# A change to a kernel

A Trainium2 kernel in raw Bass. Each change is traced through the code before it is run; then its result is given, and at the end why.

## The inputs

From the reference program:

~~~python
D_MODEL = 1024
BATCH = 1
SEQ = 512
DEPTH = 1
D_FF = 2816
FOX_HEADS = 8
FOX_HEAD_DIM = 64
FOX_WIDTH = FOX_HEADS * FOX_HEAD_DIM
Q_BLOCK = 128
GLA_HEADS = 4
GLA_DK = 64
GLA_DV = 128
GLA_KEY_WIDTH = GLA_HEADS * GLA_DK
GLA_VAL_WIDTH = GLA_HEADS * GLA_DV
GLA_GATE_RANK = 16
GLA_TAU = 16.0
GLA_CHUNK = 64
NORM_EPS = 1e-6
IN_SPLITS = [FOX_WIDTH, FOX_WIDTH, FOX_WIDTH, FOX_HEADS,
             GLA_KEY_WIDTH, GLA_KEY_WIDTH, GLA_VAL_WIDTH, GLA_GATE_RANK, GLA_VAL_WIDTH,
             D_MODEL, D_MODEL]
D_IN = sum(IN_SPLITS)
IN_OFFSETS = [sum(IN_SPLITS[:i + 1]) for i in range(len(IN_SPLITS) - 1)]
kernel_name = "hybrid_fox_gla_gated_macaron"
_drawn_inputs = setup_inputs
def setup_inputs(seed: int = 0) -> dict:
    key = jax.random.key(seed)
    ks = jax.random.split(key, 24)
    L = DEPTH
    def w(k, shape, fan_in):
        return jax.random.normal(k, shape, jnp.float32) * fan_in ** -0.5
    def gain(k, n):
        return 1.0 + 0.05 * jax.random.normal(k, (L, n), jnp.float32)
    return {
        "x": jax.random.normal(ks[0], (BATCH, SEQ, D_MODEL), jnp.float32),
        "ffn1_pre_g": gain(ks[1], D_MODEL),
        "ffn1_w_gate": w(ks[2], (L, D_MODEL, D_FF), D_MODEL),
        "ffn1_w_up": w(ks[3], (L, D_MODEL, D_FF), D_MODEL),
        "ffn1_w_down": w(ks[4], (L, D_FF, D_MODEL), D_FF),
        "ffn1_post_g": gain(ks[5], D_MODEL),
        "mix_pre_g": gain(ks[6], D_MODEL),
        "w_in": w(ks[7], (L, D_MODEL, D_IN), D_MODEL),
        "b_forget": 0.1 * jax.random.normal(ks[8], (L, FOX_HEADS), jnp.float32),
        "w_alpha_up": w(ks[9], (L, GLA_GATE_RANK, GLA_KEY_WIDTH), GLA_GATE_RANK),
        "b_alpha": 0.1 * jax.random.normal(ks[10], (L, GLA_KEY_WIDTH), jnp.float32),
        "gla_norm_g": gain(ks[11], GLA_VAL_WIDTH),
        "w_branch_fox": w(ks[12], (L, FOX_WIDTH, D_MODEL), FOX_WIDTH),
        "w_branch_gla": w(ks[13], (L, GLA_VAL_WIDTH, D_MODEL), GLA_VAL_WIDTH),
        "w_out": w(ks[14], (L, D_MODEL, D_MODEL), D_MODEL),
        "mix_post_g": gain(ks[15], D_MODEL),
        "ffn2_pre_g": gain(ks[16], D_MODEL),
        "ffn2_w_gate": w(ks[17], (L, D_MODEL, D_FF), D_MODEL),
        "ffn2_w_up": w(ks[18], (L, D_MODEL, D_FF), D_MODEL),
        "ffn2_w_down": w(ks[19], (L, D_FF, D_MODEL), D_FF),
        "ffn2_post_g": gain(ks[20], D_MODEL),
    }
def setup_inputs(seed=0):
    import zlib
    import numpy as np
    out = dict(_drawn_inputs(seed))
    spreads = {}
    factors = {'ffn2_post_g': 3.743}
    for name, (base, spread) in spreads.items():
        noise = np.random.default_rng([zlib.crc32(name.encode()), seed]).standard_normal(out[name].shape)
        drawn = base * np.exp(spread * noise) if base else spread * noise
        out[name] = __import__('jax').numpy.asarray(drawn.astype(out[name].dtype))
    for name, factor in factors.items():
        out[name] = (out[name] * factor).astype(out[name].dtype)
    return out
~~~

## The kernel

This version passes the check below. Parts that the changes do not touch are left out, as marked.

~~~python
from contextlib import ExitStack
import concourse.bass as bass
from concourse import mybir
F32 = mybir.dt.float32
F32R = mybir.dt.float32r
ACT = mybir.ActivationFunctionType
ALU = mybir.AluOpType
AX = mybir.AxisListType
P = 128
N = 512
D = 1024
FF = 2816
KD, KF, TT = D // P, FF // P, N // P
HALF = D // 2
# ... lines 15 to 17 left out
FOX_H, FOX_D = 8, 64
GLA_H, GLA_DK, GLA_DV, CHUNK = 4, 64, 128, 64
RANK, TAU = 16, 16.0
NCH = N // CHUNK
widths = [FOX_H * FOX_D] * 3 + [FOX_H, GLA_H * GLA_DK, GLA_H * GLA_DK, GLA_H * GLA_DV, RANK, GLA_H * GLA_DV, D, D]
(C_FQ, C_FK, C_FV, C_FL, C_GQ, C_GK, C_GV, C_AL, C_GR, C_GF, C_GG) = [sum(widths[:i]) for i in range(11)]
SMALL = 48
ALR = 32
# ... lines 26 to 38 stand in the diff
    return 16 * (u // SLOTS + 1)
A_FFN1, A_OUT, A_FFN2 = 0, KF, KF + KD
PAIRS = 2
def macaron_layer(nc, x, g1pre, w1g, w1u, w1d, g1post, gmpre, w_in, b_forget, w_alpha, b_alpha,
                  gla_g, w_bf, w_bg, w_out, gmpost, g2pre, w2g, w2u, w2d, g2post, out):
    with ExitStack() as ctx:
        def sb(name, shape, dt=F32):
            return ctx.enter_context(nc.sbuf_tensor(name, shape, dt))
        def sem(name):
            return ctx.enter_context(nc.semaphore(name))
# ... lines 49 to 54 left out
        u_hi = sb("u_hi", [P, KD, N], F32R)
        u_lo = sb("u_lo", [P, KD, N], F32R)
        arena = sb("arena", [P, KF, N])
        og_hi = sb("og_hi", [P, GLA_H, N], F32R)
        og_lo = sb("og_lo", [P, GLA_H, N], F32R)
        of_hi, of_lo = a_hi, a_lo
        scr = sb("scr", [P, 7 * 1024])
# ... lines 62 to 66 left out
        g_post = scr[:, 6144:7168]
        probs = scr[:, 0:1024].rearrange("p (b n) -> p b n", b=2)
        probsT = scr[:, 1024:2048].rearrange("p (b n) -> p b n", b=2)
        intra = scr[:, 2048:3072].rearrange("p (b t c) -> p b t c", b=2, t=TT)
        state = scr[:, 3072:4096].rearrange("p (n v) -> p n v", n=NCH)
# ... lines 72 to 77 stand in the diff
        sig = scr[:, 0:2048].rearrange("p (b n) -> p b n", b=4)
        part = scr[:, 2048:4096].rearrange("p (b n) -> p b n", b=4)
        kst_tok = arena[:, T_KST:T_KST + 2, :].rearrange("p a n -> p (a n)").rearrange("p (t f) -> p t f", t=TT)
        c_parts = sb("c_parts", [CROWS, N], F32R)
        c_neg = sb("c_neg", [CROWS, N], F32R)
        head_sel = sb("head_sel", [CROWS, FOX_H, 2], F32R)
        ident_r = sb("ident_r", [P, P], F32R)
        causal = sb("causal", [P, P], F32R)
        ident = sb("ident", [P, P])
# ... lines 87 to 89 left out
        eps_t = sb("eps_t", [P, 1])
        bias_small = sb("bias_small", [SMALL, 1])
        bias_alpha = sb("bias_alpha", [P, 2])
        gn = sb("gn", [P, GLA_H])
# ... lines 94 to 99 left out
        neg_max = sb("neg_max", [P, 32])
# ... lines 101 to 103 left out
        bank = ctx.enter_context(nc.psum_tensor("bank", [P, 8, HALF], F32))
# ... lines 105 to 107 left out
        g_pre_in, g_post_in, w_al_in = sem("g_pre_in"), sem("g_post_in"), sem("w_al_in")
        second_in = [sem("second_in0"), sem("second_in1")]
        hi_ready, lo_ready, unit_used = sem("hi_ready"), sem("lo_ready"), sem("unit_used")
# ... lines 111 to 114 left out
        pre_ms, pre_ve, pre_rstd = sem("pre_ms"), sem("pre_ve"), sem("pre_rstd")
        normed_ready, uT_ready, uT_hi, uT_lo = sem("normed_ready"), sem("uT_ready"), sem("uT_hi"), sem("uT_lo")
        consts, const_step = sem("consts"), sem("const_step")
        evac = sem("evac")
        z_ready, z_out = sem("z_ready"), sem("z_out")
        f_act, f_dve, c_ready, bias_set = sem("f_act"), sem("f_dve"), sem("c_ready"), sem("bias_set")
        a_act, a_dve = sem("a_act"), sem("a_dve")
        scores_ready, max_ready, exp_done = sem("scores_ready"), sem("max_ready"), sem("exp_done")
        rinv_ready, probs_ready, pt_ready, pt_copied, pv_done = (
            sem("rinv_ready"), sem("probs_ready"), sem("pt_ready"), sem("pt_copied"), sem("pv_done"))
        fox_hi, fox_lo = sem("fox_hi"), sem("fox_lo")
        kst_ready, kst_copied = sem("kst_ready"), sem("kst_copied")
        attn_ready, attn_copied, attn_masked = sem("attn_ready"), sem("attn_copied"), sem("attn_masked")
        intra_zeroed = sem("intra_zeroed")
# ... lines 129 to 135 stand in the diff
        steps = [(hh, qb) for hh in range(FOX_H) for qb in range(TT)]
        NS = len(steps)
        gla_steps = [("kst", 0), ("kst", 1)]
        for j in range(2):
            gla_steps += [("attn", 2 * j), ("attn", 2 * j + 1), ("kv", 2 * j), ("kv", 2 * j + 1),
# ... lines 141 to 147 stand in the diff
            return bank[:, 2 * t:2 * t + 2, :]
        def uT_psum(t):
# ... lines 150 to 157 stand in the diff
                plain[first + m] = col + m * P
        def kmajor(w, cols):
            return w[:, cols].rearrange("(k p) c -> p k c", p=P)
        block = ctx.enter_context(nc.Block())
        @block.sync
        def _(sp):
            def free(u, i=0):
                sp.wait_ge(lo_ready, i + (u - SLOTS + 1))
            def load(u, src, dst=None, i=0):
                free(u, i)
                dst = raw[:, slot(u), :] if dst is None else dst
                sp.dma_start(dst, src).then_inc(raw_in[slot(u)], 16)
# ... lines 170 to 187 left out
            free(U_SMALL)
            st = raw[:, slot(U_SMALL), 0:KD * SMALL].rearrange("p (k c) -> p k c", k=KD)
            sp.dma_start(st[:, :, 0:FOX_H], kmajor(w_in, slice(C_FL, C_FL + FOX_H))).then_inc(raw_in[slot(U_SMALL)], 16)
            sp.dma_start(st[:, :, ALR:ALR + RANK], kmajor(w_in, slice(C_AL, C_AL + RANK))).then_inc(second_in[0], 16)
            for u in range(U_FK, U_GATE):
                if u == U_FK + 3:
                    sp.wait_ge(y_scaled, TT)
                    sp.dma_start(w_al[ALR:ALR + RANK, :], w_alpha).then_inc(w_al_in, 16)
# ... lines 196 to 202 stand in the diff
            with sp.Fori(0, KD // 4) as i:
                for m in range(4):
                    u = U_GATE + 3 * m
                    col = i * 4 * P + m * P
                    load(u, kmajor(w_in, bass.ds(col + C_GF, P)), tiles(u), i * 12)
                    load(u + 1, kmajor(w_in, bass.ds(col + C_GG, P)), tiles(u + 1), i * 12)
                    free(u + 2, i * 12)
                    sp.nop(nofuse=True)
                    sp.dma_start(tiles(u + 2)[:, 0:4, :], kmajor(w_bf, bass.ds(col, P))).then_inc(raw_in[slot(u + 2)], 16)
                    sp.dma_start(tiles(u + 2)[:, 4:8, :], kmajor(w_bg, bass.ds(col, P))).then_inc(second_in[m % 2], 16)
# ... lines 213 to 226 left out
        def _(act):
# ... lines 228 to 233 left out
            def split(u, i=0, per=0, second=None):
                act.wait_ge(raw_in[slot(u)], i * (16 * per // SLOTS) + arrivals(u))
                if second is not None:
                    act.wait_ge(*second)
                if not isinstance(i, int) or u + per * i >= SLOTS:
                    act.wait_ge(unit_used, i * per + (u - SLOTS + 1))
                nc.scalar.activation(w_hi[:, slot(u), :], raw[:, slot(u), :], ACT.Copy).then_inc(hi_ready, 1)
# ... lines 241 to 314 left out
            split(0)
            uT_evac(2, 2)
            split(1)
            uT_evac(3, 3)
            split(2)
            split(3)
# ... lines 321 to 340 stand in the diff
                    nc.scalar.activation(fsum[0:FOX_H, :], small[0:FOX_H, :], ACT.Abs).then_inc(f_act, 1)
                    act.wait_ge(f_act, 1)
                    nc.scalar.activation(fsum[0:FOX_H, :], fsum[0:FOX_H, :], ACT.Exp, scale=-1.0).then_inc(f_act, 1)
                    act.wait_ge(f_act, 2)
                    nc.scalar.activation(fsum[0:FOX_H, :], fsum[0:FOX_H, :], ACT.Ln, bias=1.0).then_inc(f_act, 1)
                if s == 3:
                    for j in range(2):
                        act.wait_ge(z_ready, j + 1)
                        nc.scalar.activation(ga[:, j, :], bank[:, 6 + j, :], ACT.Identity,
                                             bias=bias_alpha[:, j:j + 1]).then_inc(z_out, 1)
                if s == 4:
                    act.wait_ge(z_out, 2)
                    nc.scalar.activation(gb, ga, ACT.Abs).then_inc(a_act, 1)
                    act.wait_ge(a_act, 1)
                    nc.scalar.activation(gb, gb, ACT.Exp, scale=-1.0).then_inc(a_act, 1)
                    act.wait_ge(a_act, 2)
                    nc.scalar.activation(gb, gb, ACT.Ln, bias=1.0).then_inc(a_act, 1)
                if s == 5:
                    act.wait_ge(a_dve, 2)
                    nc.scalar.activation(ga, gb, ACT.Exp, scale=1.0 / TAU).then_inc(a_act, 1)
                if s == 6:
# ... lines 362 to 379 stand in the diff
                    s = sl - 1
                    kend = (steps[s][1] + 1) * P
# ... lines 382 to 395 stand in the diff
                            nc.scalar.activation(kst_tok[:, 2 * i:2 * i + 2, :].rearrange("p t f -> p (t f)"),
                                                 gbank(i), ACT.Copy).then_inc(kst_copied, 1)
                    if kind == "attn":
                        act.wait_ge(attn_ready, n + 1)
# ... lines 400 to 406 stand in the diff
                    if kind == "o":
# ... lines 408 to 431 stand in the diff
                        v = U_GATE + 3 * m + j
                        if j < 2:
                            act.wait_ge(unit_used, i * 12 + (v + 1))
                            nc.scalar.activation(sig[:, 2 * (m % 2) + j, :], bank[:, 4 * ((m + 1) % 2) + j, :],
                                                 ACT.Sigmoid).then_inc(gate_sig, 1)
                        k = 3 * m + j + 4
                        mm = k // 3
                        second = (second_in[mm % 2], i * 32 + 16 * (mm // 2 + 1 + (mm + 1) % 2)) if k % 3 == 2 else None
                        split(v + 4, i, 12, second)
            act.wait_ge(unit_used, U_OUT)
            for k in range(4):
                act.wait_ge(merged, GLA_H + k + 1)
                split_a(U_OUT + k, arena[:, k, :])
            act.wait_ge(merged, GLA_H + KD)
# ... lines 446 to 452 left out
        def _(dve):
            V = nc.vector
            def split(u, i=0, per=0):
                dve.wait_ge(hi_ready, i * per + (u + 1))
                V.tensor_tensor(w_lo[:, slot(u), :], raw[:, slot(u), :], w_hi[:, slot(u), :].bitcast(F32),
                                ALU.subtract).then_inc(lo_ready, 1)
# ... lines 459 to 540 left out
            V.tensor_copy(head_sel[:, :, :].rearrange("p h o -> p (h o)"), arena[0:CROWS, 1, 0:2 * FOX_H]).then_inc(consts, 1)
# ... lines 542 to 547 left out
            split(0)
            uT_rest(2, 2)
            split(1)
            uT_rest(3, 3)
            split(2)
# ... lines 553 to 559 stand in the diff
                    V.scalar_tensor_tensor(fsum[0:FOX_H, :], small[0:FOX_H, :], 0.0, fsum[0:FOX_H, :],
                                           ALU.min, ALU.subtract).then_inc(f_dve, 1)
                    dve.wait_ge(f_dve, 1)
                    V.tensor_tensor_scan(cum[0:FOX_H, :], ones[0:FOX_H, 0:1].to_broadcast([FOX_H, N]), fsum[0:FOX_H, :],
                                         0.0, ALU.mult, ALU.add).then_inc(f_dve, 1)
                    dve.wait_ge(f_dve, 2)
                    for r in (0, 64):
                        last = V.tensor_copy(c_parts[r:r + FOX_H, :], cum[0:FOX_H, :])
                    last.then_inc(f_dve, 1)
                    dve.wait_ge(f_dve, 3)
                    for r in (32, 96):
                        last = V.tensor_tensor(c_parts[r:r + FOX_H, :], cum[0:FOX_H, :], c_parts[0:FOX_H, :].bitcast(F32),
                                               ALU.subtract)
                    last.then_inc(f_dve, 1)
                    dve.wait_ge(f_dve, 4)
                    V.tensor_scalar(c_neg[:, :], c_parts[:, :].bitcast(F32), -1.0, None, ALU.mult).then_inc(c_ready, 1)
                if s == 4:
                    dve.wait_ge(a_act, 3)
                    V.scalar_tensor_tensor(ga, ga, 0.0, gb, ALU.min, ALU.subtract).then_inc(a_dve, 1)
                    dve.wait_ge(a_dve, 1)
                    for j in range(2):
                        for n in range(NCH):
                            cols = slice(n * CHUNK, (n + 1) * CHUNK)
                            last = V.tensor_tensor_scan(gb[:, j, cols], ones[:, 0:1].to_broadcast([P, CHUNK]), ga[:, j, cols],
                                                        0.0, ALU.mult, ALU.add)
                    last.then_inc(a_dve, 1)
                if s == 5:
                    dve.wait_ge(a_dve, 2)
                    for j in range(2):
                        bj = gb[:, j, :].rearrange("p (n c) -> p n c", n=NCH)
                        last = V.tensor_tensor(arena[:, T_KST + j, :].rearrange("p (n c) -> p n c", n=NCH),
                                               bj[:, :, CHUNK - 1:CHUNK].to_broadcast([P, NCH, CHUNK]), bj, ALU.subtract)
                    last.then_inc(a_dve, 1)
# ... lines 593 to 615 stand in the diff
                    kend = (steps[s][1] + 1) * P
                    dve.wait_ge(exp_done, s + 1)
                    V.reciprocal(rinv[:, s:s + 1], rowsum[:, s:s + 1]).then_inc(rinv_ready, 1)
                    dve.wait_ge(rinv_ready, s + 1)
                    V.tensor_scalar(probs[:, s % 2, 0:kend], probs[:, s % 2, 0:kend], rinv[:, s:s + 1], None,
                                    ALU.mult).then_inc(probs_ready, 1)
# ... lines 622 to 638 stand in the diff
                                dve.wait_ge(state_ready, j * (NCH - 1) + c)
                                V.scalar_tensor_tensor(state[:, c + 1, :], state[:, c, :], decay[:, j, c:c + 1],
# ... lines 641 to 658 stand in the diff
                    v = U_GATE + 3 * m
                    split(v + 4, i, 12)
                    split(v + 5, i, 12)
                    dve.wait_ge(gate_sig, i * 8 + (2 * m + 2))
                    dve.wait_ge(unit_used, i * 12 + (v + 3))
                    V.tensor_tensor(part[:, s0:s0 + 2, :], sig[:, s0:s0 + 2, :], bank[:, b0 + 2:b0 + 4, :],
                                    ALU.mult).then_inc(gate_mul, 1)
                    dve.wait_ge(gate_mul, i * 4 + (m + 1))
                    V.tensor_tensor(arena[:, bass.ds(i * 4 + m, 1), :], part[:, s0:s0 + 1, :], part[:, s0 + 1:s0 + 2, :],
                                    ALU.add).then_inc(merged, 1)
                    split(v + 6, i, 12)
            for k in range(4):
                dve.wait_ge(merged, GLA_H + k + 1)
                split_a(A_OUT + k, U_OUT + k, arena[:, k, :])
            dve.wait_ge(merged, GLA_H + KD)
            for k in range(4, KD):
                split(U_OUT + k)
                split_a(A_OUT + k, U_OUT + k, arena[:, k, :])
            boundary(2, U_FFN2)
            ffn(U_FFN2, 1, A_FFN2)
            boundary(3, None)
        @block.tensor
        def _(pe):
# ... lines 682 to 690 stand in the diff
                    mm(dst, w_hi[:, slot(u), w], rhs_lo[:, k - k0, :], start=False, stop=False)
                    last = mm(dst, w_lo[:, slot(u), w], rhs_hi[:, k - k0, :], start=False, stop=k == k1)
                return last
            def token_product(u, t, first, final):
                s, toks = slot(u), slice(t * P, (t + 1) * P)
                for a, w in ((a_hi, w_hi), (a_hi, w_lo), (a_lo, w_hi)):
                    for c in range(2):
                        last = mm(bank[:, 2 * t + c, :], a[:, s, toks], w[:, s, c * HALF:(c + 1) * HALF],
                                  start=first and a is a_hi and w is w_hi, stop=final and a is a_lo)
                return last
            def transposes(q, t):
                pe.wait_ge(normed_ready, q + 1)
                for k in range(KD):
                    last = nc.tensor.transpose(bank[:, 2 * t + k // 4, (k % 4) * P:(k % 4 + 1) * P],
# ... lines 705 to 723 left out
            def ffn(u0, layer, a0, b):
# ... lines 725 to 732 left out
                def down(k, i=0, first=False):
                    weights(ud + k, i, 4)
                    pe.wait_ge(a_lo_ready, i * 4 + (a0 + k + 1))
                    for n, t in enumerate((0, 2, 3, 1)):
                        if first and t < 2:
                            pe.wait_ge(hidden_ready, PAIRS + layer * KF + KF - 1 + t)
                        last = token_product(ud + k, t, first, False)
                    last.then_inc(unit_used, 1)
# ... lines 741 to 745 left out
                down(16)
                down(17)
                last_units(b, ud + 18, a0 + 18)
            pe.wait_ge(consts, 1)
            for t in range(TT):
# ... lines 751 to 758 stand in the diff
                    pe.wait_ge(evac, bank_evac[v])
                if v in (U_FQ + 1, U_FQ + 2):
                    pe.wait_ge(z_out, v - U_FQ)
                if s == 0:
                    sm = slot(v)
                    for k in range(KD):
                        w = slice(k * SMALL, (k + 1) * SMALL)
                        mm(bank[0:SMALL, 0, :], w_hi[:, sm, w], u_hi[:, k, :], start=k == 0, stop=False)
                        mm(bank[0:SMALL, 0, :], w_hi[:, sm, w], u_lo[:, k, :], start=False, stop=False)
                        last = mm(bank[0:SMALL, 0, :], w_lo[:, sm, w], u_hi[:, k, :], start=False, stop=k == KD - 1)
# ... lines 769 to 781 stand in the diff
                last.then_inc(unit_used, 1)
                if s == 2:
                    pe.wait_ge(evac, 1)
                    pe.wait_ge(w_al_in, 16)
# ... lines 786 to 802 stand in the diff
                    crows = slice(rows.start, rows.start + 32 + FOX_H)
# ... lines 804 to 837 stand in the diff
                                c = (t % 2) * 2 * P + j * P
                                last = nc.tensor.transpose(dst[:, c:c + P], arena[:, T_KST + j, t * P:(t + 1) * P], ident[:, :])
                        last.then_inc(kst_ready, 1)
                    if kind == "attn":
                        rows = slice(64 * (n % 2), 64 * (n % 2) + 64)
                        for t in range(TT):
                            toks = slice(t * P, (t + 1) * P)
                            last = mm(dst[:, toks], arena[rows, T_GK + n // 2, toks], arena[rows, T_GQ + n // 2, toks],
                                      start=True, stop=True)
                        last.then_inc(attn_ready, 1)
                    if kind == "kv":
                        j, part_n = n // 2, n % 2
                        pe.wait_ge(kst_copied, 2)
                        for c in range(part_n, NCH - 1, 2):
                            rows = slice(CHUNK * part_n, CHUNK * part_n + CHUNK)
                            for e in range(2):
                                hh = 2 * j + e
# ... lines 855 to 857 left out
                        last.then_inc(kv_ready, 1)
                    if kind == "o":
# ... lines 860 to 862 left out
                        for t in range(TT):
                            mm(dst[:, t * P:(t + 1) * P], arena[:, T_GV + t, n * GLA_DV:(n + 1) * GLA_DV],
                               intra[:, n % 2, t, :], start=True, stop=False)
                            for c in (2 * t, 2 * t + 1):
                                if c:
                                    cols = slice(c * CHUNK, (c + 1) * CHUNK)
                                    last = mm(dst[:, cols], state[rows_k, c, :], arena[rows_k, T_GQ + n // 2, cols],
                                              start=False, stop=c % 2 == 1)
                        last.then_inc(o_ready, 1)
# ... lines 872 to 891 stand in the diff
                for t in (2, 3, 0, 1):
                    if k == 0:
                        pe.wait_ge(merged, GLA_H + (KD - 1 if t >= 2 else KD))
                    last = token_product(U_OUT + k, t, k == 0, False)
                last.then_inc(unit_used, 1)
            last_units(2, U_OUT + 4, A_OUT + 4)
            ffn(U_FFN2, 1, A_FFN2, 3)
        @block.gpsimd
        def _(pool):
# ... lines 901 to 904 left out
            G.memset(ident[:, :], 0.0).then_inc(const_step, 1)
# ... lines 906 to 938 left out
            for n in range(GLA_H):
                pool.wait_ge(attn_copied, 2 * n + 2)
                for c in range(2):
                    rows = slice(c * CHUNK, (c + 1) * CHUNK)
                    blk = intra[rows, n % 2, :, rows]
                    G.affine_select(out=blk, in_=blk, compare_op=ALU.is_ge, fill=0.0, base=0,
                                    pattern=[[0, TT], [1, CHUNK]], channel_multiplier=-1).then_inc(attn_masked, 1)
            pool.wait_ge(on_ready, GLA_H)
            G.dma_start(g_pre, gain(g2pre)).then_inc(g_pre_in, 16)
            G.dma_start(g_post, gain(gmpost)).then_inc(g_post_in, 16)
            for t in range(TT):
                post(TT + t, False)
                pre(2 * TT + t)
            pool.wait_ge(y_scaled, 2 * TT)
            G.dma_start(g_post, gain(g2post)).then_inc(g_post_in, 16)
            for t in range(TT):
# ... lines 955 to 972 left out
~~~

## The check

Each version is built for the chip and then run in the instruction-level simulator with its race detector on. The run must end, and the outputs must be finite and agree with the reference within bounds. A version can fail by a data race, a semaphore race, a deadlock, NaN or inf, wrong values, a read of memory that it has not written, or a refusal by the build. The simulator fills memory that was never written with NaN and refuses most reads of bytes that still belong to an earlier tile. The race detector takes semaphore waits and drains, with what follows from them, as order. Queue order serves between TensorE's matmuls and transposes, except in the row-tile case below; on another engine it does not order a compute instruction's write after an earlier compute instruction's read, whatever the distance. It also counts as data races, when nothing orders them, two engines on one PSUM bank and 32-partition quadrant, reads included; two matmuls from different row tiles of one tiling mode into one bank and quadrant; and two Pool instructions in which different Q7 cores both read or both write the same 16 partitions, the cores being counted from each operand's start partition. A wait on an engine's compute instruction covers its earlier compute instructions. Most reads of SBUF or PSUM bytes last written under another tensor's name are refused, padding included.

## Change 1, to the kernel above

~~~diff
--- before.py
+++ after.py
@@ -26,13 +26,16 @@
 FFN_UNITS = 2 * KF + KF
 U_FFN1 = 0
 U_MIX = U_FFN1 + FFN_UNITS
-(U_SMALL, U_FK, U_FQ, U_FV, U_GQ, U_GK, U_GV, U_GR, U_GATE, U_OUT, U_FFN2) = [
-    U_MIX + x for x in (0, 1, 5, 9, 13, 15, 17, 21, 25, 49, 57)]
+(U_SMALL, U_FK, U_FQ, U_FV, U_GV, U_GQ, U_GK, U_GR, U_GATE, U_OUT, U_FFN2) = [
+    U_MIX + x for x in (0, 1, 5, 9, 13, 17, 19, 21, 25, 49, 57)]
+INPUT = U_GQ - U_MIX
+B_S, B_PT, B_OT, B_FILL, B_GLA = 1, 3, 0, 5, 6
 U_END = U_FFN2 + FFN_UNITS
 CROWS = 96 + FOX_H
 MASKED = -1e30
 T_Q, T_K, T_V, T_GV, T_GQ, T_GK, T_KST = 0, 4, 8, 12, 16, 18, 20
 T_OG = (T_GK, T_GQ, T_GK + 1, T_GQ + 1)
+T_GR = (T_Q, T_Q + 1, T_K, T_K + 1)
 def slot(u):
     return u % SLOTS
 def arrivals(u):
@@ -72,6 +75,7 @@
         ga = scr[:, 4096:5120].rearrange("p (j n) -> p j n", j=2)
         gb = scr[:, 5120:6144].rearrange("p (j n) -> p j n", j=2)
         small = scr[:, 6144:6656]
+        gr_exp = small
         fsum = scr[:, 6656:7168]
         w_al = scr[:, 6656:6656 + 2 * P]
         sq, rstd_g = ga, gb
@@ -129,7 +133,8 @@
         kv_ready, state_ready = sem("kv_ready"), sem("state_ready")
         o_ready, sq_ready, gms_ready, gla_act, on_ready = (
             sem("o_ready"), sem("sq_ready"), sem("gms_ready"), sem("gla_act"), sem("on_ready"))
-        gr_sig, gr_mul, og_raw, og_hi_ready = sem("gr_sig"), sem("gr_mul"), sem("og_raw"), sem("og_hi_ready")
+        gr_e, gr_step, gr_ready = sem("gr_e"), sem("gr_step"), sem("gr_ready")
+        og_raw, og_hi_ready = sem("og_raw"), sem("og_hi_ready")
         merged = sem("merged")
         gate_sig, gate_mul = sem("gate_sig"), sem("gate_mul")
         out_done = sem("out_done")
@@ -141,7 +146,7 @@
                           ("o", 2 * j), ("ms", 2 * j), ("o", 2 * j + 1), ("ms", 2 * j + 1)]
         cum = scr[:, 2048:2560]
         def feature_bank(u):
-            for first, banks in ((U_FK, (1, 2, 3, 4)), (U_FQ, (5, 6, 7, 0)), (U_GQ, (5, 6)), (U_GK, (7, 0))):
+            for first, banks in ((U_FK, (1, 2, 3, 4)), (U_FQ, (5, 6, 7, 0))):
                 if first <= u < first + len(banks):
                     return banks[u - first]
         def y_tile(t):
@@ -150,8 +155,13 @@
             return bank[:, 2 * t:2 * t + 2, :].rearrange("p b (k n) -> p (b k) n", k=KD // 2)
         def gain(g):
             return g.rearrange("(o n) -> o n", o=1).to_broadcast([P, D])
+        gla_slots = {18: (0, 1), 19: (2, 3), 20: (4, 5), 21: (6,), 22: (7,), 23: (8,), 24: (9,),
+                     25: (10, 11), 26: (12, 13), 27: (14,), 28: (15,), 29: (16,), 30: (17,)}
+        gated_slots = {24: 0, 26: 1, 30: 2, 34: 3}
+        SLOTS_B = NS + 4
+        FILLED = {4 * (f + 1): f for f in range(8)}
         def gbank(g):
-            return bank[:, 6 + g % 2, :]
+            return bank[:, B_GLA + g % 2, :]
         plain = {}
         for first, count, col in ((U_FK, 4, C_FK), (U_FQ, 4, C_FQ), (U_GQ, 2, C_GQ), (U_GK, 2, C_GK), (U_GR, 4, C_GR)):
             for m in range(count):
@@ -196,7 +206,7 @@
                 if u in plain:
                     load(u, kmajor(w_in, slice(plain[u], plain[u] + P)), tiles(u))
                 else:
-                    first, col = (U_FV, C_FV) if u < U_GQ else (U_GV, C_GV)
+                    first, col = (U_FV, C_FV) if u < U_GV else (U_GV, C_GV)
                     k = 2 * (u - first)
                     load(u, w_in[k * P:(k + 2) * P, col:col + N].rearrange("(k p) c -> p k c", p=P),
                          raw[:, slot(u), :].rearrange("p (k c) -> p k c", k=2))
@@ -321,20 +331,20 @@
             ffn(U_FFN1, 0, A_FFN1)
             boundary(1, U_MIX, small_next=True)
             act.wait_ge(const_in, 16 * len(consts_dma))
-            for s in range(21):
+            for s in range(INPUT):
                 v = U_MIX + s
                 act.wait_ge(unit_used, v + 1)
                 if s == 0:
                     nc.scalar.activation(small[0:SMALL, :], bank[0:SMALL, 0, :], ACT.Identity,
                                          bias=bias_small[:, :]).then_inc(evac, 1)
                 elif v in plain:
-                    dst, m = [(d, v - f) for f, n, d in ((U_FK, 4, T_K), (U_FQ, 4, T_Q), (U_GQ, 2, T_GQ), (U_GK, 2, T_GK))
-                              if f <= v < f + n][0]
-                    nc.scalar.activation(arena[:, dst + m, :], bank[:, feature_bank(v), :], ACT.Copy,
-                                         scale=0.125 if dst in (T_Q, T_GQ) else 1.0).then_inc(evac, 1)
+                    tile = T_K + v - U_FK if v < U_FQ else T_Q + v - U_FQ
+                    nc.scalar.activation(arena[:, tile, :], bank[:, feature_bank(v), :], ACT.Copy,
+                                         scale=1.0 if v < U_FQ else FOX_D ** -0.5).then_inc(evac, 1)
                 elif v in (U_FV + 3, U_GV + 3):
                     for t in range(TT):
-                        nc.scalar.activation(arena[:, (T_V if v < U_GQ else T_GV) + t, :], bank[:, 1 + t, :],
+                        tile, b0 = (T_V, 1) if v < U_GV else (T_GV, 5)
+                        nc.scalar.activation(arena[:, tile + t, :], bank[:, (b0 + t) % 8, :],
                                              ACT.Copy).then_inc(evac, 1)
                 if s == 1:
                     act.wait_ge(evac, 1)
@@ -362,18 +372,24 @@
                     act.wait_ge(a_dve, 3)
                     kst = arena[:, T_KST:T_KST + 2, :]
                     nc.scalar.activation(kst, kst, ACT.Exp, scale=1.0 / TAU).then_inc(a_act, 1)
-                if s == 15:
-                    act.wait_ge(a_dve, 5)
-                    nc.scalar.activation(ga, gb, ACT.Exp, scale=-1.0 / TAU).then_inc(a_act, 1)
                 split(v + 4)
-            for sl in range(NS + 2):
+            for sl in range(SLOTS_B):
+                if sl in FILLED:
+                    f = FILLED[sl]
+                    v = U_GQ + f
+                    tile, scale = ((T_GQ + f, GLA_DK ** -0.5) if v < U_GK else (T_GK + v - U_GK, 1.0) if v < U_GR
+                                   else (T_GR[v - U_GR], 1.0))
+                    act.wait_ge(unit_used, v + 1)
+                    if v >= U_GR:
+                        act.wait_ge(scores_ready, 16)
+                    nc.scalar.activation(arena[:, tile, :], bank[:, B_FILL, :], ACT.Copy, scale=scale).then_inc(evac, 1)
                 if sl < NS:
                     hh, qb = steps[sl]
                     kend = (qb + 1) * P
                     act.wait_ge(max_ready, sl + 1)
                     if sl >= 2:
                         act.wait_ge(pt_ready, sl - 1)
-                    nc.scalar.activation(probs[:, sl % 2, 0:kend], bank[:, sl % 2, 0:kend], ACT.Exp,
+                    nc.scalar.activation(probs[:, sl % 2, 0:kend], bank[:, B_S + sl % 2, 0:kend], ACT.Exp,
                                          bias=neg_max[:, sl:sl + 1],
                                          accum_out=rowsum[:, sl:sl + 1]).then_inc(exp_done, 1)
                 if 1 <= sl <= NS:
@@ -382,14 +398,28 @@
                     act.wait_ge(pt_ready, s + 1)
                     if s >= 2:
                         act.wait_ge(pv_done, s - 1)
-                    nc.scalar.activation(probsT[:, s % 2, 0:kend], bank[:, 2 + s % 2, 0:kend],
+                    nc.scalar.activation(probsT[:, s % 2, 0:kend], bank[:, B_PT + s % 2, 0:kend],
                                          ACT.Copy).then_inc(pt_copied, 1)
                 if sl >= 9 and (sl - 9) % 8 == 0:
                     p = (sl - 9) // 8
                     act.wait_ge(pv_done, 8 * p + 8)
-                    nc.scalar.activation(of_hi[:, p, :], bank[:, 4 + p % 2, :], ACT.Copy).then_inc(fox_hi, 1)
-                if sl < len(gla_steps):
-                    kind, n = gla_steps[sl]
+                    nc.scalar.activation(of_hi[:, p, :], bank[:, B_OT, :], ACT.Copy).then_inc(fox_hi, 1)
+                if sl == 10:
+                    act.wait_ge(a_dve, 5)
+                    nc.scalar.activation(ga, gb, ACT.Exp, scale=-1.0 / TAU).then_inc(a_act, 1)
+                if sl in FILLED:
+                    if v >= U_GR:
+                        act.wait_ge(evac, 18 + f)
+                        if v > U_GR:
+                            act.wait_ge(gr_ready, v - U_GR)
+                        nc.scalar.activation(gr_exp, arena[:, tile, :], ACT.Exp, scale=-1.0).then_inc(gr_e, 1)
+                    split(v + 4, second=(second_in[0], 32) if v + 4 == U_GATE + 2 else None)
+                if sl in gated_slots:
+                    n = gated_slots[sl]
+                    act.wait_ge(og_raw, n + 1)
+                    nc.scalar.activation(og_hi[:, n, :], arena[:, T_OG[n], :], ACT.Copy).then_inc(og_hi_ready, 1)
+                for g in gla_slots.get(sl, ()):
+                    kind, n = gla_steps[g]
                     if kind == "kst" and n == 1:
                         act.wait_ge(kst_ready, 2)
                         for i in range(2):
@@ -400,7 +430,7 @@
                         act.wait_ge(intra_zeroed, 1)
                         if n >= 2:
                             act.wait_ge(o_ready, n - 1)
-                        src = gbank(sl).rearrange("p (t c) -> p t c", t=TT)
+                        src = gbank(g).rearrange("p (t c) -> p t c", t=TT)
                         for c in range(2):
                             rows = slice(c * CHUNK, (c + 1) * CHUNK)
                             nc.scalar.activation(intra[rows, n % 2, :, rows], src[rows, :, rows], ACT.Copy).then_inc(attn_copied, 1)
@@ -408,24 +438,16 @@
                         act.wait_ge(o_ready, n + 1)
                         if n >= 2:
                             act.wait_ge(gms_ready, n - 1)
-                        nc.scalar.activation(sq[:, n % 2, :], gbank(sl), ACT.Square).then_inc(sq_ready, 1)
+                        nc.scalar.activation(sq[:, n % 2, :], gbank(g), ACT.Square).then_inc(sq_ready, 1)
                     if kind == "ms":
                         act.wait_ge(gms_ready, n + 1)
                         if n >= 2:
                             act.wait_ge(on_ready, n - 1)
-                        nc.scalar.activation(rstd_g[:, n % 2, :], gbank(sl), ACT.Ln, bias=eps_t[:, :]).then_inc(gla_act, 1)
+                        nc.scalar.activation(rstd_g[:, n % 2, :], gbank(g), ACT.Ln, bias=eps_t[:, :]).then_inc(gla_act, 1)
                         act.wait_ge(gla_act, 2 * n + 1)
                         nc.scalar.activation(rstd_g[:, n % 2, :], rstd_g[:, n % 2, :], ACT.Exp,
                                              scale=-0.5).then_inc(gla_act, 1)
-            for hh in range(GLA_H + 1):
-                if hh < GLA_H:
-                    act.wait_ge(unit_used, U_GR + hh + 1)
-                    nc.scalar.activation(sig[:, hh, :], bank[:, hh, :], ACT.Sigmoid).then_inc(gr_sig, 1)
-                    split(U_GR + hh + 4, second=(second_in[0], 32) if hh == 2 else None)
-                if hh >= 1:
-                    act.wait_ge(og_raw, hh)
-                    nc.scalar.activation(og_hi[:, hh - 1, :], arena[:, T_OG[hh - 1], :], ACT.Copy).then_inc(og_hi_ready, 1)
-            act.wait_ge(merged, GLA_H)
+            act.wait_ge(pv_done, NS)
             with act.Fori(0, KD // 4) as i:
                 for m in range(4):
                     for j in range(3):
@@ -553,7 +575,7 @@
             split(3)
             ffn(U_FFN1, 0, A_FFN1)
             boundary(1, U_MIX)
-            for s in range(21):
+            for s in range(INPUT):
                 v = U_MIX + s
                 if s == 1:
                     dve.wait_ge(f_act, 3)
@@ -593,23 +615,12 @@
                     dve.wait_ge(a_act, 4)
                     ends = ga.rearrange("p j (n c) -> p j n c", n=NCH)[:, :, :, CHUNK - 1]
                     V.tensor_copy(decay[:, :, :], ends).then_inc(a_dve, 1)
-                if s == 14:
-                    dve.wait_ge(evac, 15)
-                    qin = arena[:, T_GQ:T_GQ + 2, :]
-                    V.tensor_tensor(qin, qin, ga, ALU.mult).then_inc(a_dve, 1)
-                if s == 16:
-                    dve.wait_ge(evac, 17)
-                    dve.wait_ge(a_act, 5)
-                    kin, kst = arena[:, T_GK:T_GK + 2, :], arena[:, T_KST:T_KST + 2, :]
-                    V.tensor_tensor(kst, kst, kin, ALU.mult).then_inc(a_dve, 1)
-                    dve.wait_ge(a_act, 6)
-                    V.tensor_tensor(kin, kin, ga, ALU.mult).then_inc(a_dve, 1)
                 split(v + 4)
-            for sl in range(NS + 2):
+            for sl in range(SLOTS_B):
                 if sl < NS:
                     kend = (steps[sl][1] + 1) * P
                     dve.wait_ge(scores_ready, sl + 1)
-                    V.tensor_reduce(neg_max[:, sl:sl + 1], bank[:, sl % 2, 0:kend], AX.X, ALU.max,
+                    V.tensor_reduce(neg_max[:, sl:sl + 1], bank[:, B_S + sl % 2, 0:kend], AX.X, ALU.max,
                                     negate=True).then_inc(max_ready, 1)
                 if 1 <= sl <= NS:
                     s = sl - 1
@@ -622,17 +633,49 @@
                 if sl >= 9 and (sl - 9) % 8 == 0:
                     p = (sl - 9) // 8
                     dve.wait_ge(fox_hi, p + 1)
-                    V.tensor_tensor(of_lo[:, p, :], bank[:, 4 + p % 2, :], of_hi[:, p, :].bitcast(F32),
+                    V.tensor_tensor(of_lo[:, p, :], bank[:, B_OT, :], of_hi[:, p, :].bitcast(F32),
                                     ALU.subtract).then_inc(fox_lo, 1)
-                if sl < len(gla_steps):
-                    kind, n = gla_steps[sl]
+                if sl == 9:
+                    dve.wait_ge(evac, 19)
+                    qin = arena[:, T_GQ:T_GQ + 2, :]
+                    V.tensor_tensor(qin, qin, ga, ALU.mult).then_inc(a_dve, 1)
+                if sl == 17:
+                    dve.wait_ge(evac, 21)
+                    dve.wait_ge(a_act, 6)
+                    kin, kst = arena[:, T_GK:T_GK + 2, :], arena[:, T_KST:T_KST + 2, :]
+                    V.tensor_tensor(kst, kst, kin, ALU.mult).then_inc(a_dve, 1)
+                    V.tensor_tensor(kin, kin, ga, ALU.mult).then_inc(a_dve, 1)
+                if sl in FILLED:
+                    split(U_GQ + FILLED[sl] + 4)
+                if sl - 1 in FILLED and FILLED[sl - 1] >= 4:
+                    n = FILLED[sl - 1] - 4
+                    dve.wait_ge(gr_e, n + 1)
+                    V.tensor_scalar(gr_exp, gr_exp, 1.0, None, ALU.add).then_inc(gr_step, 1)
+                    dve.wait_ge(gr_step, 2 * n + 1)
+                    V.reciprocal(gr_exp, gr_exp).then_inc(gr_step, 1)
+                    dve.wait_ge(gr_step, 2 * n + 2)
+                    gr = arena[:, T_GR[n], :]
+                    V.tensor_tensor(gr, gr, gr_exp, ALU.mult).then_inc(gr_ready, 1)
+                if sl in gated_slots:
+                    n = gated_slots[sl]
+                    dve.wait_ge(gr_ready, n + 1)
+                    dve.wait_ge(on_ready, n + 1)
+                    tile = arena[:, T_OG[n], :]
+                    V.tensor_tensor(tile, tile, arena[:, T_GR[n], :], ALU.mult).then_inc(og_raw, 1)
+                if sl - 1 in gated_slots:
+                    n = gated_slots[sl - 1]
+                    dve.wait_ge(og_hi_ready, n + 1)
+                    V.tensor_tensor(og_lo[:, n, :], arena[:, T_OG[n], :], og_hi[:, n, :].bitcast(F32),
+                                    ALU.subtract).then_inc(merged, 1)
+                for g in gla_slots.get(sl, ()):
+                    kind, n = gla_steps[g]
                     if kind == "kv" and n % 2:
                         j = n // 2
                         dve.wait_ge(kv_ready, n + 1)
                         if j:
                             dve.wait_ge(o_ready, 2)
                         for c in range(NCH - 1):
-                            kv = gbank(sl - 1 + c % 2)[:, (c // 2) * GLA_DV:(c // 2 + 1) * GLA_DV]
+                            kv = gbank(g - 1 + c % 2)[:, (c // 2) * GLA_DV:(c // 2 + 1) * GLA_DV]
                             if c == 0:
                                 V.tensor_copy(state[:, 1, :], kv).then_inc(state_ready, 1)
                             else:
@@ -641,18 +684,8 @@
                                                        kv, ALU.mult, ALU.add).then_inc(state_ready, 1)
                     if kind == "ms":
                         dve.wait_ge(gla_act, 2 * n + 2)
-                        V.scalar_tensor_tensor(arena[:, T_OG[n], :], gbank(sl - 1), gn[:, n:n + 1], rstd_g[:, n % 2, :],
+                        V.scalar_tensor_tensor(arena[:, T_OG[n], :], gbank(g - 1), gn[:, n:n + 1], rstd_g[:, n % 2, :],
                                                ALU.mult, ALU.mult).then_inc(on_ready, 1)
-            for hh in range(GLA_H):
-                dve.wait_ge(gr_sig, hh + 1)
-                V.tensor_tensor(part[:, hh, :], sig[:, hh, :], bank[:, hh, :], ALU.mult).then_inc(gr_mul, 1)
-                dve.wait_ge(gr_mul, hh + 1)
-                dve.wait_ge(on_ready, hh + 1)
-                tile = arena[:, T_OG[hh], :]
-                V.tensor_tensor(tile, tile, part[:, hh, :], ALU.mult).then_inc(og_raw, 1)
-                split(U_GR + hh + 4)
-                dve.wait_ge(og_hi_ready, hh + 1)
-                V.tensor_tensor(og_lo[:, hh, :], tile, og_hi[:, hh, :].bitcast(F32), ALU.subtract).then_inc(merged, 1)
             with dve.Fori(0, KD // 4) as i:
                 for m in range(4):
                     b0, s0 = 4 * ((m + 1) % 2), 2 * (m % 2)
@@ -682,9 +715,7 @@
             mm = nc.tensor.matmul
             def weights(u, i=0, per=0):
                 pe.wait_ge(lo_ready, i * per + (u + 1))
-            def feature_product(u, dst, k_tiles=range(KD), rhs_hi=None, rhs_lo=None):
-                rhs_hi, rhs_lo = (u_hi, u_lo) if rhs_hi is None else (rhs_hi, rhs_lo)
-                k0, k1 = k_tiles[0], k_tiles[-1]
+            def feature_product(u, dst, k_tiles=range(KD), rhs_hi=u_hi, rhs_lo=u_lo, k0=0, k1=KD - 1):
                 for k in k_tiles:
                     w = slice(k * P, (k + 1) * P)
                     mm(dst, w_hi[:, slot(u), w], rhs_hi[:, k - k0, :], start=k == k0, stop=False)
@@ -751,8 +782,8 @@
                 transposes(t, t)
             ffn(U_FFN1, 0, A_FFN1, 1)
             pe.wait_ge(uT_lo, 2 * TT)
-            bank_evac = {U_FQ + 3: 1, U_FV: 5, U_GQ: 6, U_GQ + 1: 7, U_GK: 8, U_GK + 1: 9, U_GV: 13}
-            for s in range(21):
+            bank_evac = {U_FQ + 3: 1, U_FV: 5, U_GV: 9}
+            for s in range(INPUT):
                 v = U_MIX + s
                 weights(v)
                 if v in bank_evac:
@@ -769,13 +800,13 @@
                 elif v in plain:
                     last = feature_product(v, bank[:, feature_bank(v), :])
                 else:
-                    first = U_FV if v < U_GQ else U_GV
+                    first, b0 = (U_FV, 1) if v < U_GV else (U_GV, 5)
                     for kk in range(2):
                         k = 2 * (v - first) + kk
                         w = slice(kk * HALF, (kk + 1) * HALF)
                         for t in range(TT):
                             toks = slice(t * P, (t + 1) * P)
-                            dst = bank[:, 1 + t, :]
+                            dst = bank[:, (b0 + t) % 8, :]
                             mm(dst, u_hi[:, k, toks], w_hi[:, slot(v), w], start=k == 0, stop=False)
                             mm(dst, u_hi[:, k, toks], w_lo[:, slot(v), w], start=False, stop=False)
                             last = mm(dst, u_lo[:, k, toks], w_hi[:, slot(v), w], start=False, stop=k == KD - 1)
@@ -786,17 +817,16 @@
                     for j in range(2):
                         mm(bank[:, 6 + j, :], w_al[ALR:ALR + RANK, j * P:(j + 1) * P], small[ALR:ALR + RANK, :],
                            start=True, stop=True).then_inc(z_ready, 1)
-            pe.wait_ge(evac, 21)
+            pe.wait_ge(evac, 13)
             pe.wait_ge(c_ready, 1)
-            pe.wait_ge(a_dve, 7)
             read = {"kst": lambda n: (kst_copied, n + 1), "attn": lambda n: (attn_copied, 2 * n + 2),
                     "kv": lambda n: (state_ready, (NCH - 1) * (n // 2 + 1)), "o": lambda n: (on_ready, n + 1),
                     "ms": lambda n: (gla_act, 2 * n + 1)}
-            for sl in range(NS + 2):
+            for sl in range(SLOTS_B):
                 if sl < NS:
                     hh, qb = steps[sl]
                     kend, rows, toks = (qb + 1) * P, slice(64 * (hh % 2), 64 * (hh % 2) + 64), slice(qb * P, (qb + 1) * P)
-                    dst = bank[:, sl % 2, 0:kend]
+                    dst = bank[:, B_S + sl % 2, 0:kend]
                     if sl >= 2:
                         pe.wait_ge(exp_done, sl - 1)
                     mm(dst, arena[rows, T_Q + hh // 2, toks], arena[rows, T_K + hh // 2, 0:kend], start=True, stop=False)
@@ -804,34 +834,38 @@
                     sel_h = head_sel[crows, hh, 0:1]
                     mm(dst, c_parts[crows, toks], sel_h.to_broadcast([32 + FOX_H, kend]), start=False, stop=False)
                     mm(dst, sel_h.to_broadcast([32 + FOX_H, P]), c_neg[crows, 0:kend], start=False, stop=False)
-                    mm(bank[:, sl % 2, qb * P:kend], ident_r[:, :], causal[:, :], start=False, stop=True).then_inc(scores_ready, 1)
-                if 1 <= sl <= NS:
-                    s = sl - 1
-                    pe.wait_ge(probs_ready, s + 1)
-                    if s >= 2:
-                        pe.wait_ge(pt_copied, s - 1)
-                    for kb in range(steps[s][1] + 1):
-                        cols = slice(kb * P, (kb + 1) * P)
-                        last = nc.tensor.transpose(bank[:, 2 + s % 2, cols], probs[:, s % 2, cols], ident[:, :])
-                    last.then_inc(pt_ready, 1)
-                if sl >= 2:
+                    mm(dst[:, qb * P:kend], ident_r[:, :], causal[:, :], start=False, stop=True).then_inc(scores_ready, 1)
+                if sl < NS:
+                    v, k0 = U_GQ + sl // 4, 2 * (sl % 4)
+                    if k0 == 0:
+                        weights(v)
+                        pe.wait_ge(evac, 17 + sl // 4 if sl else 14)
+                    last = feature_product(v, bank[:, B_FILL, :], (k0, k0 + 1))
+                    if k0 == 6:
+                        last.then_inc(unit_used, 1)
+                if 2 <= sl < NS + 2:
                     s = sl - 2
                     hh, qb = steps[s]
                     pair = hh // 2
                     pe.wait_ge(pt_copied, s + 1)
-                    if s % 8 == 0 and pair >= 2:
-                        pe.wait_ge(fox_lo, pair - 1)
+                    if s == 0:
+                        pe.wait_ge(evac, 17)
+                    elif s % 8 == 0:
+                        pe.wait_ge(fox_lo, pair)
                     for kb in range(qb + 1):
-                        last = mm(bank[64 * (hh % 2):64 * (hh % 2) + 64, 4 + pair % 2, qb * P:(qb + 1) * P],
+                        last = mm(bank[64 * (hh % 2):64 * (hh % 2) + 64, B_OT, qb * P:(qb + 1) * P],
                                   arena[:, T_V + kb, hh * FOX_D:(hh + 1) * FOX_D], probsT[:, s % 2, kb * P:(kb + 1) * P],
                                   start=kb == 0, stop=kb == qb)
                     last.then_inc(pv_done, 1)
-                if sl < len(gla_steps):
-                    kind, n = gla_steps[sl]
-                    if sl >= 2:
-                        pk, pn = gla_steps[sl - 2]
+                for g in gla_slots.get(sl, ()):
+                    kind, n = gla_steps[g]
+                    if g == 0:
+                        pe.wait_ge(evac, 17)
+                        pe.wait_ge(a_dve, 7)
+                    if g >= 2:
+                        pk, pn = gla_steps[g - 2]
                         pe.wait_ge(*read[pk](pn))
-                    dst = gbank(sl)
+                    dst = gbank(g)
                     if kind == "kst":
                         for t in (2 * n, 2 * n + 1):
                             for j in range(2):
@@ -872,20 +906,32 @@
                     if kind == "ms":
                         pe.wait_ge(sq_ready, n + 1)
                         mm(dst, mean_g[:, :], sq[:, n % 2, :], start=True, stop=True).then_inc(gms_ready, 1)
-            for hh in range(GLA_H):
-                weights(U_GR + hh)
-                feature_product(U_GR + hh, bank[:, hh, :]).then_inc(unit_used, 1)
+                if 1 <= sl <= NS:
+                    s = sl - 1
+                    pe.wait_ge(probs_ready, s + 1)
+                    if s >= 2:
+                        pe.wait_ge(pt_copied, s - 1)
+                    for kb in range(steps[s][1] + 1):
+                        cols = slice(kb * P, (kb + 1) * P)
+                        last = nc.tensor.transpose(bank[:, B_PT + s % 2, cols], probs[:, s % 2, cols], ident[:, :])
+                    last.then_inc(pt_ready, 1)
+            pe.wait_ge(evac, 25)
+            pe.wait_ge(pt_copied, NS)
+            pe.wait_ge(on_ready, GLA_H)
             with pe.Fori(0, KD // 4) as i:
                 for m in range(4):
                     b0, v = 4 * ((m + 1) % 2), U_GATE + 3 * m
                     pe.wait_ge(merged, i * 4 + (m + 3))
+                    if m == 1:
+                        pe.wait_ge(fox_lo, FOX_H // 2)
                     for j in range(2):
                         weights(v + j, i, 12)
                         feature_product(v + j, bank[:, b0 + j, :]).then_inc(unit_used, 1)
                     weights(v + 2, i, 12)
                     pe.wait_ge(merged, GLA_H)
-                    feature_product(v + 2, bank[:, b0 + 2, :], range(4), of_hi, of_lo)
-                    feature_product(v + 2, bank[:, b0 + 3, :], range(4, 8), og_hi, og_lo).then_inc(unit_used, 1)
+                    pe.wait_ge(fox_lo, FOX_H // 2)
+                    feature_product(v + 2, bank[:, b0 + 2, :], range(4), of_hi, of_lo, 0, 3)
+                    feature_product(v + 2, bank[:, b0 + 3, :], range(4, 8), og_hi, og_lo, 4, 7).then_inc(unit_used, 1)
             for k in range(4):
                 weights(U_OUT + k)
                 pe.wait_ge(a_lo_ready, A_OUT + k + 1)
~~~

### Trace

1. Hunks in order.
 - Unit order becomes `U_GV`=13, `U_GQ`=17, `U_GK`=19, `U_GR`=21 (relative to `U_MIX`). `INPUT`=17. Banks: scores 1,2, transposes 3,4, output 0, filler 5, GLA 6,7. `T_GR` reuses the tiles of `T_Q` and `T_K`.
 - `gr_exp = small`, which is `scr[:, 6144:6656]`.
 - New semaphores `gr_e`, `gr_step`, `gr_ready`. `gr_sig` and `gr_mul` go.
 - `feature_bank` shrinks. `gla_slots`, `gated_slots`, `FILLED` and `SLOTS_B`=36 are added. `gbank` uses 6 + g % 2.
 - SP: only the comparison that picks V weights changes.
 - ACT: 17 input steps; filler evacuation, the gate's Exp and the `og_hi` copy enter the slot loop; the GR tail goes.
 - DVE: `qin` moves to slot 9, `kst`/`kin` to slot 17, the sigmoid steps and gating into slots.
 - PE: new `bank_evac`, filler products, PV before transposes, new final waits. Pool has no hunk.

2. `evac` by hand: s=0 gives 1, FK 5, FQ 9, FV (four at s=12) 13, GV (four at s=16) 17, then 18+f for filler f, ending at 25. GV uses banks 5,6,7,0, and its wait `U_GV: 9` covers FQ out of those banks. FV waits 5 for banks 1–4. After the input loop `evac` 13 frees 1–4. Filler 0 waits 14, which is bank 5. Filler f waits 17+f, the copy of filler f-1. PV at s=0 and g=0 wait 17. PSUM handover closes here.

3. Can the filler deadlock? Filler f ends on PE at sl=4f+3 with `last.then_inc(unit_used, 1)`. ACT takes it at sl=4f+4 before that slot's exp. PE waits for that copy after its scores(4f+4). ACT's preceding slot needs transposes of s=4f+2, which PE issues at the end of sl=4f+3. No cycle. DVE splits U_GQ..U_GK+1 at s=13..16 and units 21..28 at the fillers; the gate loop resumes at `v + 4`, unit 29. `second_in[0]` at 32 belongs to f=6, unit `U_GATE + 2`. Counts agree.

4. PV: s=sl-2 waits `pt_copied` sl-1, whose transposes were issued at sl-1. Bank 0 is reused at s=8,16,24 after `fox_lo` 1,2,3, made on DVE at sl=9,17,25. PE waits at sl=10,18,26. The last pair is taken at sl=33, below 36. This closes.

5. `a_dve`: s=4 gives 2, s=5 3, s=6 4, `qin` at sl=9 5, `kst` 6, `kin` 7. ACT at sl=10 waits 5 before rewriting `ga`; DVE waits `a_act` 6 at sl=17; PE's g=0 at sl=18 waits 7. Those cross-engine edges hold. One same-engine pair is doubtful: `V.tensor_tensor(kst, kst, kin, ALU.mult)` reads `kin`, and the next DVE line writes `kin` with no wait on `a_dve` 6. The check's rule does not let a Vector queue order a write after an earlier read. The version that passed had `dve.wait_ge(a_act, 6)` between them, but ACT's increment followed only `a_dve` 5, so that wait did not cover the read either. The detector's treatment of this pair is therefore uncertain; it stays a possible race.

6. Are the `T_GR` tiles free? ACT waits `scores_ready` 16 before writing from f=4 on. Sixteen steps are heads 0–3, which read T_Q, T_Q+1, T_K and T_K+1. The later heads read tiles +2 and +3. This closes by `act.wait_ge(scores_ready, 16)`.

7. Gating: `on_ready` 1..4 come from g=7, 9, 15, 17, at slots 22, 24, 28, 30. Gating runs at 24, 26, 30, 34, needing `gr_ready` n+1, made at DVE slots 21, 25, 29, 33. ACT's `og_hi` follows `og_raw`, and `og_lo` a slot later gives `merged` up to 4 at sl=35. No cycle.

8. Who else owns the bytes of `gr_exp`? It covers `scr[:, 6144:6656]`. The old contents of `small` are read early: PE's z products are covered by ACT's `z_ready` waits, and DVE's `fsum` step precedes `c_ready`, which the scores wait on. But `g_post = scr[:, 6144:7168]` covers the same 512 columns. Does its next writer wait for the last use of `gr_exp`?

9. The last uses: `FILLED` maps 32 to f=7, so ACT at sl=32 executes `nc.scalar.activation(gr_exp, arena[:, tile, :], ACT.Exp, scale=-1.0)` for n=3. DVE at sl=33 adds 1, takes the reciprocal and reads it for `gr_ready` 4. The Pool side is printed and unchanged: `pool.wait_ge(on_ready, GLA_H)`, then `G.dma_start(g_pre, gain(g2pre))` and `G.dma_start(g_post, gain(gmpost))`. `GLA_H` is 4. `on_ready` reaches 4 with ms 3, g=17, slot 30.

10. Could something carry slot 33 into `on_ready` 4? DVE makes that increment at sl=30, before its sl=33 instructions in program order, so it covers none of them. ACT's `gla_act` 8, which it waits on, is also issued at sl=30, before sl=32. Pool's earlier waits, `attn_copied` up to 8, belong to attn 3 at an earlier slot. Between the wait and the two DMAs no `gr_ready` or `merged` is awaited. In the other direction, ACT's waits at sl=32 are `unit_used`, `scores_ready`, `evac` and `gr_ready` 3; none is `g_post_in`. Nothing orders the DMA write of columns 6144–7167 against the Exp's write of 6144–6655, nor against DVE's accesses.

11. Is it a real overlap, not just a missing proof? The DMA becomes free to issue after slot 30, while ACT and DVE still have slots 32 and 33 ahead. The Trainium skill's DMA page makes the completion semaphore the ordering a kernel author has. If the DMA lands first, half of the mixer's post gain is overwritten by gate data; if last, the gate of head 3 is spoiled. In the earlier version the GR gate used `sig` and `part` (columns 0–4095), and `small` was dead by `on_ready` 4, so the Pool wait sufficed then.

12. Remaining: `sq` first writes `ga` at slot 21, after PE's `a_dve` 7. PE's gate loop first writes banks 4–7 and then 0–3, behind `evac` 25, `pt_copied` 32, `on_ready` 4 and, at m=1, `fox_lo` 4. `act.wait_ge(pv_done, NS)` precedes `sig`, which overlaps `probs`. Those close.

13. Weighing: the `kin` pair of step 5 comes earlier but is only possible. The `g_post` DMA against `gr_exp` is unordered on every schedule, since both sides' waits are printed and none links them. Either is a data race. Wrong values would follow from the second, but the race detector should report first.

Verdict before the run: it fails with a data race (chance of passing: 4 in 100).

### Result

The version failed with a data race.

~~~text
RaceCondition: Single-core race (core 0)
WRITE(scr) without proper synchronization with prior op WRITE(scr) that updates g_post_in to 32, but this WRITE only waited on g_post_in >= 16. The prior op is SDMA packets on SWDGE queue 0 (qPoolDynamic) engines 0,1,2,3,4,5,6,7,8,9,10,11,12,13,14,15 (#4 on engine 0).
Prior Instruction I-5447 :  PL DMACopy out=[dt.float32@scr_set+6144:[[7168, 128], [1, 1024]]] in=[dt.float32@in_mix_post_g_set:[[0, 128], [1, 1024]]] queue=qPoolDynamic mode=Copy oob_is_err=True cce_op=AluOpType.bypass single_packet=False ant_dge_precooked=False  update:S[g_post_in]+=16
Current Instruction I-1062 : ACT Activation wait:S[gr_ready]>=3 out=[dt.float32@scr_set+6144:[[7168, 128], [1, 512]]] in=[dt.float32@arena_set+2560:[[11264, 128], [1, 512]], 0, -1, 0] func=ActivationFunctionType.Exp  update:S[gr_e]++1
~~~

## Trying a fix

Steps 8 to 11 found this fault. The Exp that waits `gr_ready` 3 writes `gr_exp` at 6144; the prior DMA raising `g_post_in` to 32 writes `g_post`, released by `on_ready` 4 alone. Pool must also await `gr_ready` 4, which follows DVE's last read.

~~~diff
--- before.py
+++ after.py
@@ -991,4 +991,5 @@
                                     pattern=[[0, TT], [1, CHUNK]], channel_multiplier=-1).then_inc(attn_masked, 1)
             pool.wait_ge(on_ready, GLA_H)
+            pool.wait_ge(gr_ready, GLA_H)
             G.dma_start(g_pre, gain(g2pre)).then_inc(g_pre_in, 16)
             G.dma_start(g_post, gain(gmpost)).then_inc(g_post_in, 16)
~~~

`gr_ready` 4 comes at slot 33 after the last Exp, both steps and the last read of `gr_exp`, so the DMA follows them all. None of those waits for Pool's later work, so no cycle appears. The `kin` pair of step 5 was not reported, though the reported Exp ran after `on_ready` 4, hence after slot 17. The remaining risk is a hidden fault in the gate loop or left-out lines. Chance of passing: 82 in 100.

The patched version passed the check.

The run confirms the repair in the simulator; the patched version was not run on a chip. The patch cures the reported race, but adds more order than it needs: placed before both loads, the new wait also holds back the `g_pre` load, which the message does not involve. The `kin` pair is unpatched and passed; the printed code shows no other place to mend.

## Why change 1 failed

The deciding rule is the check's: only semaphore waits and drains, with what follows from them, order accesses on different engines. Before the change, `on_ready` 4 sufficed because `small` was dead by then and the gate used `sig` and `part`.

A chip is exposed too: depending on timing, gate data replaces half the post gain, or gains enter the gate of head 3 (not run).

The trace in hindsight. Steps 8 to 10 decided it and reached the reported pair; step 9 names the instruction, n=3 at slot 32.

Step 10 is false in one list: "ACT's waits at sl=32 are `unit_used`, `scores_ready`, `evac` and `gr_ready` 3". For s=31 ACT also waits `pt_ready` 32 and `pv_done` 30 before that Exp. Neither carries `g_post_in` 32, so the finding stands.

Step 5 misplaces one increment: "s=5 3, s=6 4". By the line numbers, the `decay` copy (from line 593, `dve.wait_ge(a_act, 4)`) directly follows line 592 inside DVE's `if s == 5:`, so s=5 gives both 3 and 4. The later counts 5, 6 and 7 are unaffected.

Step 11 is too broad in "if last, the gate of head 3 is spoiled": the gate is spoiled only by gain bytes that land in those columns between the Exp's write and DVE's last read of `gr_exp`. A load that lands wholly after that read harms neither. The pair is unordered either way, so the finding stands.

Step 5's open doubt, `kst` reading `kin` just before `kin` is rewritten, remains in the patched version, which passed. The detector therefore does not reject that pair; a chip run is not shown.

To carry over. When a change gives a dead scratch range a new, later user, find every other name over those columns and check that the next writer's wait covers the new last use; here the `on_ready` wait preceded a DMA into `g_post` and no longer covered `gr_exp`.
